# A change to a kernel

A Trainium2 kernel in raw Bass. Each change is traced through the code before it is run; then its result is given, and at the end why.

## The inputs

From the reference program:

~~~python
D_MODEL = 1024
BATCH = 1
SEQ = 1024
DEPTH = 1
GRID_W = 64
N_MEM = 256
HEAD_DIM = 64
NA_HEADS = 8
NA_WIDTH = NA_HEADS * HEAD_DIM
NA_KH = 8
NA_KW = 16
RW_HEADS = 4
RW_WIDTH = RW_HEADS * HEAD_DIM
RW_LORA_W = 64
RW_LORA_A = 64
RW_LORA_G = 128
RW_PROJ = 3 * RW_WIDTH + 2 * RW_LORA_W + 2 * RW_LORA_A + RW_LORA_G
MEM_HEADS = 4
MEM_WIDTH = MEM_HEADS * HEAD_DIM
D_MIX = NA_WIDTH + RW_WIDTH + MEM_WIDTH
P_IN = 3 * NA_WIDTH + RW_PROJ + MEM_WIDTH
MOE_GROUPS = 4
MOE_EXPERTS_PER_GROUP = 4
MOE_EXPERTS = MOE_GROUPS * MOE_EXPERTS_PER_GROUP
MOE_TOP_K = 2
MOE_D_FF = 512
MOE_BLOCK = 128
RMS_EPS = 1e-6
RW_GN_EPS = 64e-5
kernel_name = 'hybrid_natten_rwkv7_hmoe_encoder'
~~~

The reference program's inputs, by name, type and shape:

~~~text
x: float32 [1, 1024, 1024]
mem: float32 [1, 256, 1024]
attn_norm_w: float32 [1, 1024]
w_in: float32 [1, 1024, 2944]
na_q_norm_w: float32 [1, 64]
na_k_norm_w: float32 [1, 64]
na_rpb: float32 [1, 8, 15, 31]
rw_mu_prev: float32 [1, 1152]
rw_mu_next: float32 [1, 1152]
rw_w0: float32 [1, 2, 256]
rw_w2: float32 [1, 2, 64, 256]
rw_a0: float32 [1, 2, 256]
rw_a2: float32 [1, 2, 64, 256]
rw_g2: float32 [1, 128, 256]
rw_k_k: float32 [1, 256]
rw_k_a: float32 [1, 256]
rw_r_k: float32 [1, 4, 64]
rw_ln_w: float32 [1, 256]
rw_ln_b: float32 [1, 256]
mem_norm_w: float32 [1, 1024]
w_mem_kv: float32 [1, 1024, 512]
mem_q_norm_w: float32 [1, 64]
mem_k_norm_w: float32 [1, 64]
w_out: float32 [1, 1024, 1024]
ffn_norm_w: float32 [1, 1024]
moe_w_group: float32 [1, 1024, 4]
moe_b_group: float32 [1, 4]
moe_w_expert: float32 [1, 1024, 16]
moe_b_expert: float32 [1, 16]
moe_w_gate: float32 [1, 16, 1024, 512]
moe_w_up: float32 [1, 16, 1024, 512]
moe_w_down: float32 [1, 16, 512, 1024]
~~~

## The kernel

This version passes the check below. Parts that the changes do not touch are left out, as marked.

~~~python
from contextlib import ExitStack
import math
import concourse.bass as bass
from concourse import mybir
F32 = mybir.dt.float32
I32 = mybir.dt.int32
ALU = mybir.AluOpType
ACT = mybir.ActivationFunctionType
AX = mybir.AxisListType
ds = bass.ds
P = 128
D = 1024
KD = D // P
SEQ = 1024
TT = SEQ // P
NMEM = 256
HD = 64
GRID_W = 64
ROWS = SEQ // GRID_W
KH, KW = 8, 16
# ... lines 21 to 23 left out
C_Q, C_K, C_V, C_RW, C_MQ, C_ALL = 0, 4, 8, 12, 21, 23
RWC = C_MQ - C_RW
CHUNK = 64
NCH = SEQ // CHUNK
# ... lines 28 to 34 left out
DECAY = math.exp(-0.5)
# ... lines 36 to 42 left out
NPC = _n
# ... lines 44 to 54 left out
def counter(nc, stack, name):
    sem = stack.enter_context(nc.semaphore(name))
    nc.gpsimd.sem_inc(sem, ONE)
    return sem
def dma_counter(nc, stack, name):
    return stack.enter_context(nc.semaphore(name))
# ... lines 61 to 63 left out
S_R, S_K, S_V, S_LW, S_LA, S_LG = (C_RW + n for n in (0, 2, 4, 6, 7, 8))
S_BONUS = (S_R, S_R + 1)
UNITS = [(d, p) for d in range(2) for p in range(RW_PAIRS)]
HALVES = [(h, half) for h in range(2) for half in range(2)]
SIDE = 32
def step_chunk(i, d):
    return i if d == 0 else NCH - 1 - i
def norm_transpose(nc, s, src, tiles, dst, w_col, room, tag):
    with ExitStack() as c:
        xn = c.enter_context(nc.sbuf_tensor("nt_xn" + tag, [P, 2, D], F32))
        sq = c.enter_context(nc.sbuf_tensor("nt_sq" + tag, [P, D], F32))
        st = c.enter_context(nc.sbuf_tensor("nt_st" + tag, [P, 2, 4], F32))
        spare = c.enter_context(nc.sbuf_tensor("nt_spare" + tag, [P, 1], F32))
        ps = c.enter_context(nc.psum_tensor("nt_ps" + tag, [P, 2, KD, P], F32))
# ... lines 78 to 83 left out
        stored = counter(nc, c, "nt_stored" + tag)
# ... lines 85 to 140 left out
def memory_kv(nc, s):
    with ExitStack() as c:
        w = s.kv_w
        ps = c.enter_context(nc.psum_tensor("kv_ps", [P, 4, 512], F32))
# ... lines 145 to 170 left out
def bias_table(pool, s, filled, placed):
    rpb = s.inp["na_rpb"]
    row = 15 * GRID_W
    H = 2 * NA_PAIRS
# ... lines 175 to 181 left out
    for h in range(H):
        src = bass.AP(rpb.tensor, h * 15 * 31 + KW - 1 - KW // 2, [[0, 49], [31, 15], [1, KW]])
        pool.dma_start(spot(h, 8 * row, [[row + 1, 49], [GRID_W, 15], [1, KW]]), src).then_inc(placed, 16)
        n += 1
    for qc in [*range(8), *range(57, 64)]:
        cs = min(max(qc - KW // 2, 0), GRID_W - KW)
        src = bass.AP(rpb.tensor, cs - qc + KW - 1, [[15 * 31, H], [31, 15], [1, KW]])
        pool.dma_start(spot(0, qc * row + cs, [[GRID_W * row, H], [GRID_W, 15], [1, KW]]), src).then_inc(placed, 16)
        n += 1
    pool.wait_ge(placed, 16 * n)
ORDER = [S_LW, S_K, S_K + 1, S_LA, S_R, S_R + 1, S_LG, S_V, S_V + 1, *range(C_Q, C_Q + 4), *range(C_K, C_K + 4),
# ... lines 193 to 196 left out
def projection(nc, s):
    with ExitStack() as c:
        def sb(name, shape):
            return c.enter_context(nc.sbuf_tensor("pj_" + name, shape, F32))
# ... lines 201 to 207 stand in the diff
        ps = c.enter_context(nc.psum_tensor("pj_ps", [P, 2, 2, 512], F32))
        ps_n = c.enter_context(nc.psum_tensor("pj_ps_n", [P, SEQ], F32))
        ps_g = c.enter_context(nc.psum_tensor("pj_ps_g", [P, 2, 512], F32))
        loaded = [sem(f"loaded{u}") for u in range(2)]
        zeroed, filled, bias_filled, bias_placed, stored = sem("zeroed"), s.filled, s.bias_filled, s.bias_placed, s.unit_stored
        done, out0, rw_out, plain_out = (sem(n) for n in ("done", "out0", "rw_out", "plain_out"))
        squared, sum_ready, std_ready, normed, own = (sem(n) for n in ("squared", "sum", "std", "normed", "own"))
        prepared, tanh_in, sig_in = (sem(n) for n in ("prepared", "tanh_in", "sig_in"))
        round_done, taken, lora_in = (sem(n) for n in ("round_done", "taken", "lora_in"))
        kk_scaled, kk_squared, kk_rooted, kk_ready = (sem("kk_" + n) for n in ("scaled", "squared", "rooted", "ready"))
        cum_ready, exped, exped_part, scaled, kd_ready, bonus_ready, b_ready, unit_ready = (
            sem(n) for n in ("cum", "exped", "exped_part", "scaled", "kd", "bonus", "b", "unit_ready"))
        a_out, a_stored, a_in, finished, t_stored = (sem(n) for n in ("a_out", "a_stored", "a_in", "finished", "t_stored"))
# ... lines 221 to 225 left out
        dt = s.mixT[:, 3, :].rearrange("p (g j) -> p g j", j=SIDE)
        zero = s.proj[:, 0, :]
        w2, a2, g2 = (s.proj[:, 2, n * 256:(n + 1) * 256] for n in range(3))
        kk_sq = [s.proj[:, S_V + p, :] for p in range(RW_PAIRS)]
        key_sum = [s.proj[:, 3, :], s.proj[:, S_LG, :]]
        lw = [s.proj[:, C_V + d, :] for d in range(2)]
# ... lines 232 to 238 stand in the diff
        ti = [square(s.proj[:, S_LA, :]), square(spare_unit[:, SEQ:2 * SEQ])]
        tmp = s.proj[:, S_LG, :]
        tanh_lw, sig_lg = s.proj[:, S_LW, :], s.proj[:, S_LG, :]
        memory_k = s.mkT[:, :, :].rearrange("p a n -> p (a n)")
        def chunks(ap):
            return ap.rearrange("p (c t) -> p c t", t=CHUNK)
        def kk(p):
            return s.mixT[:, 6 + p, :]
        def item(t):
            if t == 1:
                return 0, memory_k, s.par("mk_w", 1)
            if FIRST_NORMED <= t < FIRST_NORMED + 10:
                n = t - FIRST_NORMED
                return 1 + n, s.proj[:, ORDER[t - 1], :], (qw[:, 0:1] if n < 4 else s.par("nak_w", 1) if n < 8 else qw[:, 1:2])
            return None
        @block.gpsimd
        def _(pool):
# ... lines 256 to 259 left out
            bias_table(pool, s, bias_filled, bias_placed)
            pool.wait_ge(filled, 16 * (NBLK - SURE))
            for p in range(RW_PAIRS):
                pool.wait_ge(kk_ready, p + 1)
# ... lines 264 to 289 stand in the diff
                    sp.wait_ge(stored[0], 32)
                sp.dma_start(dst.rearrange("p i j -> p (i j)"), s.a_dram[p]).then_inc(a_in, 16)
            def store_inverses(p):
                sp.wait_ge(finished, p + 1)
                for d, src in enumerate((ti[p], am[p])):
                    sp.dma_start(s.t_dram[p, d * 64:(d + 1) * 64], src[d * 64:(d + 1) * 64, :, :].rearrange("p i j -> p (i j)")).then_inc(t_stored, 16)
            for t, col in enumerate(ORDER):
                if t >= 2:
                    sp.wait_ge(done, 2 * (t - 1))
                sp.dma_start(w[:, t % 2, :, :], w_in[:, :, col * P:(col + 1) * P]).then_inc(loaded[t % 2], 16)
                if t == 1:
# ... lines 301 to 307 stand in the diff
            for p in range(RW_PAIRS):
                store_inverses(p)
            sp.wait_ge(t_stored, 64)
        @block.tensor
        def _(pe):
            rounds = 0
            def begin():
                nonlocal rounds
                if rounds:
                    pe.wait_ge(taken, rounds)
                rounds += 1
            def lora(lhsT, rhs):
                begin()
                for half in range(2):
                    mm = pe.matmul(ps_g[:, half, :], lhsT, rhs[:, half * 512:(half + 1) * 512], start=True, stop=True)
                mm.then_inc(round_done, 1)
            def decay(d, p):
                lora(w2[d * HD:(d + 1) * HD, p * P:(p + 1) * P], tanh_lw[d * HD:(d + 1) * HD, :])
            def rate(d, p):
                lora(a2[d * HD:(d + 1) * HD, p * P:(p + 1) * P], s.proj[d * HD:(d + 1) * HD, S_LA, :])
# ... lines 328 to 344 stand in the diff
                for k in range(8):
                    tok = slice((part * 8 + k) * CHUNK, (part * 8 + k + 1) * CHUNK)
                    for h in range(2):
                        p0, p1 = h * HD, (h + 1) * HD
                        mm = pe.matmul(ps_g[p0:p1, h, k * HD:(k + 1) * HD], s.proj[p0:p1, S_V + p, tok], s.ident[p0:p1, p0:p1], start=True, stop=True)
                mm.then_inc(round_done, 1)
            for t in range(C_ALL):
# ... lines 352 to 356 left out
                for half in range(2):
# ... lines 358 to 369 left out
                    now = 2 * t + half + 1
# ... lines 371 to 379 left out
                    if now in (9, 10):
                        rate(now - 9, 0)
                    if now == 13:
                        pe.wait_ge(cum_ready, 1)
                    if now == 14:
                        pe.wait_ge(exped, 2)
                    if now in (13, 14):
                        decay(now - 13, 1)
                    if now in (15, 16):
                        pe.wait_ge(b_ready, now - 14)
# ... lines 390 to 410 stand in the diff
                act.wait_ge(round_done, (7 if p else 1) + d)
                act.activation(lw[d].rearrange("p (a n) -> p a n", a=2), ps_g[:, :, :], ACT.Sigmoid, bias=s.par("w0", 4)[:, 2 * d + p:2 * d + p + 1])\
                    .then_inc(taken, 1)
            def rate(d, p):
                act.wait_ge(round_done, (9 if p else 5) + d)
                act.activation(a[d].rearrange("p (a n) -> p a n", a=2), ps_g[:, :, :], ACT.Sigmoid, bias=s.par("a0", 4)[:, 2 * d + p:2 * d + p + 1])\
                    .then_inc(taken, 1)
            def exponents(d, p):
# ... lines 419 to 426 stand in the diff
            def key_square(p):
                act.wait_ge(kk_scaled, p + 1)
                act.activation(kk_sq[p], kk(p), ACT.Square).then_inc(kk_squared, 1)
            def key_root(p):
# ... lines 431 to 440 stand in the diff
                o.then_inc(taken, 1)
            for t, col in enumerate(ORDER):
                if item(t) is not None:
# ... lines 444 to 450 left out
                if t == 2:
                    key_square(0)
                    exponents(0, 0)
# ... lines 454 to 462 stand in the diff
                    ln = rows.shape[1]
                    act.wait_ge(sum_ready, n + 1)
                    if n:
                        act.wait_ge(normed, n)
                    act.activation(std[:, 0:ln], ps_n[:, 0:ln], ACT.Sqrt, bias=s.eps, scale=1.0 / HD).then_inc(std_ready, 1)
                if t == 1:
                    decay(0, 0)
                if t == 4:
                    rate(0, 0)
                if t == 6:
# ... lines 473 to 484 stand in the diff
                    act.wait_ge(prepared, 1)
                    act.activation(s.proj[:, col, :], both, ACT.Copy, scale=keep[:, col - C_RW:col - C_RW + 1]).then_inc(out0, 1)
                else:
# ... lines 488 to 499 left out
                if t == 6:
                    decay(1, 1)
                    act.wait_ge(rw_out, 7)
# ... lines 503 to 514 stand in the diff
            def then(ins):
                nonlocal count
                count += 1
                ins.then_inc(own, 1)
                dve.wait_ge(own, count)
            def shifted(t):
                n = ORDER[t] - C_RW
                src, dst = ps[:, t % 2, :, :].rearrange("p a b -> p (a b)"), s.proj[:, ORDER[t], :]
                dve.wait_ge(out0, t + 1)
                then(dve.scalar_tensor_tensor(out=dst[:, 1:], in0=src[:, :-1], scalar=s.par("mu_p", RWC)[:, n:n + 1], in1=dst[:, 1:],
                                              op0=ALU.mult, op1=ALU.add))
                dve.scalar_tensor_tensor(out=dst[:, :-1], in0=src[:, 1:], scalar=s.par("mu_n", RWC)[:, n:n + 1], in1=dst[:, :-1],
                                         op0=ALU.mult, op1=ALU.add).then_inc(rw_out, 1)
            def normalise(t):
                n, rows, weight = item(t)
                ln = rows.shape[1]
                dve.wait_ge(std_ready, n + 1)
                then(dve.reciprocal(std[:, 0:ln], std[:, 0:ln]))
                dve.scalar_tensor_tensor(out=rows, in0=rows, scalar=weight, in1=std[:, 0:ln], op0=ALU.mult, op1=ALU.mult).then_inc(normed, 1)
            def scale_key(p):
                dve.wait_ge(rw_out, 2 + p)
                dve.tensor_scalar(kk(p), s.proj[:, S_K + p, :], s.par("k_k", 2)[:, p:p + 1], None, ALU.mult).then_inc(kk_scaled, 1)
            def key_direction(p):
                dve.wait_ge(taken, 3 + p)
                then(dve.tensor_scalar(kk_sq[p], kk_sq[p], 1e-12, None, ALU.max))
                then(dve.reciprocal(kk_sq[p], kk_sq[p]))
                dve.tensor_tensor(kk(p), kk(p), kk_sq[p], ALU.mult).then_inc(kk_ready, 1)
# ... lines 542 to 588 stand in the diff
            def invert_rows(p, rows):
                for i in rows:
                    tm = tmp[:, 0:i * i].rearrange("p (c j) -> p c j", j=i)
                    then(dve.tensor_tensor(tm, am[p][:, i:i + 1, 0:i].to_broadcast([P, i, i]), ti[p][:, 0:i, 0:i], ALU.mult))
                    then(dve.tensor_reduce(ti[p][:, 0:i, i], tm, AX.X, ALU.add))
            def finish(p):
                dve.tensor_copy(am[p][64:128, :, :], ti[p][64:128, :, :].rearrange("p i j -> p j i")).then_inc(finished, 1)
            for n, name in enumerate(("naq_w", "mq_w")):
                then(dve.tensor_scalar(qw[:, n:n + 1], s.par(name, 1), HD ** -0.5, None, ALU.mult))
            then(dve.tensor_tensor(keep[:, :], s.par("mu_p", RWC), s.par("mu_n", RWC), ALU.add))
            dve.tensor_scalar(keep[:, :], keep[:, :], -1.0, 1.0, ALU.mult, ALU.add).then_inc(prepared, 1)
# ... lines 600 to 608 left out
            cumulate(1, 0)
# ... lines 610 to 615 left out
            for d in range(2):
                update_key(d, 0)
            sum_keys(0)
# ... lines 619 to 659 stand in the diff
    pairs = MEM_PAIRS if memory else NA_PAIRS
    nk = NMEM if memory else KH * GRID_W
    kt = nk // P
# ... lines 663 to 666 left out
    with ExitStack() as c:
        def sb(name, shape):
            return c.enter_context(nc.sbuf_tensor(f"at{tag}_{name}", shape, F32))
        def sem(name):
            return counter(nc, c, f"at{tag}_{name}")
# ... lines 672 to 685 left out
        zeroed, q_ready, v_copied, v_turned, v_ready = (sem(n) for n in ("zeroed", "q", "vcopy", "vturn", "vready"))
        bias_in = [sem(f"bias{u}") for u in range(2)]
        scored, biased, exped, inv_sum, normed = (sem(n) for n in ("scored", "biased", "exped", "invsum", "normed"))
        turned, pt_ready, summed, stored = (sem(n) for n in ("turned", "pt", "summed", "stored"))
# ... lines 690 to 695 left out
        def lay_out(eng, j):
            for h in range(2):
                p0, p1 = h * HD, (h + 1) * HD
# ... lines 699 to 718 left out
        def _(pe):
            def body(j, i, u):
                pe.wait_ge(q_ready, j * 2 + 2 + ONE)
                def turn_values():
                    pe.wait_ge(v_copied, j + 1 + ONE)
                    for b in range(vb):
                        pe.wait_ge(v_ready, j * vb + max(b - 1, 0) + ONE)
                        for m in range(4 * b, min(4 * b + 4, nv)):
                            mm = pe.transpose(ps_v[:, b % 2, (m % 4) * P:(m % 4 + 1) * P], vst[:, m * HD:m * HD + P], s.ident)
                        mm.then_inc(v_turned, 1)
# ... lines 729 to 759 left out
        def _(dve):
# ... lines 761 to 767 left out
            def body(j, i, u):
                if not memory:
                    dve.wait_ge(bias_in[u], i * 16 + 16 + ONE)
                for r in range(G + 4):
# ... lines 772 to 785 left out
                    if r >= 4:
                        q = r - 4
                        dve.wait_ge(summed, j * G + q + 1 + ONE)
                        for h in range(2):
                            p0, p1 = h * HD, (h + 1) * HD
                            o = dve.tensor_copy(s.mixT[p0:p1, ds(j + c_mix, 1), q * HD:(q + 1) * HD],
                                                ps_o[p0:p1, q % 2, p0:p1].unsqueeze(1))
                        o.then_inc(stored, 1)
            each_pair(dve, body)
        @block.scalar
        def _(act):
            def body(j, i, u):
                if not memory:
                    act.wait_ge(v_turned, j * vb + ONE)
                    act.activation(vst[:, :].unsqueeze(1), s.proj[:, ds(j + C_V, 1), :], ACT.Copy).then_inc(v_copied, 1)
# ... lines 801 to 819 left out
def scan(nc, s):
    NU = len(UNITS)
    with ExitStack() as c:
        def sb(name, shape):
            return c.enter_context(nc.sbuf_tensor("sc_" + name, shape, F32))
        def sem(name):
# ... lines 826 to 833 stand in the diff
        lm = sb("lm", [P, NU, 512])
        btv = sb("btv", [P, NU, 256])
        wu = sb("wu", [P, NU, 4, HD])
# ... lines 837 to 843 stand in the diff
        w_sum, w_out, first_sum, first_out, low_sum, low_out, u_sum, u_out, y_sum, y_out, s_out = (
            sem(n) for n in ("w_sum", "w_out", "first_sum", "first_out", "low_sum", "low_out", "u_sum", "u_out", "y_sum", "y_out", "s_out"))
        nc.all_engine_barrier()
        block = c.enter_context(nc.Block())
        def matrix(d, h, chunk, half):
            return ((d * 2 + h) * NCH + chunk) * 2 + half
        @block.sync
# ... lines 851 to 866 stand in the diff
                if i >= 4:
                    sp.wait_ge(u_sum, NU * (i - 3))
                for q, (h, half) in enumerate(HALVES):
                    for d in range(2):
                        src = bass.AP(s.t_dram.tensor, matrix(d, h, step_chunk(i, d), half) * SIDE * SIDE,
                                      [[SIDE, SIDE], [P * SIDE * SIDE, 2], [1, SIDE]])
                        sp.dma_start(ring[q * SIDE:(q + 1) * SIDE, i % 4, 2 * d:2 * d + 2, q * SIDE:(q + 1) * SIDE], src).then_inc(ring_in[i % 4], 16)
            for i in range(NCH):
                load_units(i)
# ... lines 876 to 912 stand in the diff
                    if n == 0:
                        pe.wait_ge(ring_in[i % 4], 128 * (i // 4 + 1))
                    pe.wait_ge(w_out, at + 1)
                    pe.matmul(ps[:, n, 1, 256:320], t_inv[:, n, :], wu[:, n, 0, :], start=True, stop=True).then_inc(first_sum, 1)
                for n in range(NU):
                    at = i * NU + n
                    pe.wait_ge(first_out, at + 1)
                    pe.matmul(ps[:, n, 1, 320:384], lm[:, n, 0:P], wu[:, n, 1, :], start=True, stop=True).then_inc(low_sum, 1)
                for n in range(NU):
                    at = i * NU + n
                    pe.wait_ge(low_out, at + 1)
                    pe.matmul(ps[:, n, 1, 384:448], t_inv[:, n, :], wu[:, n, 2, :], start=True, stop=True).then_inc(u_sum, 1)
                for n, (d, p) in enumerate(UNITS):
                    at = i * NU + n
                    v = vt[:, p, step_chunk(i, d), :]
                    pe.wait_ge(u_out, at + 1)
# ... lines 929 to 935 stand in the diff
        def _(dve):
            dve.memset(st[:, :, :], 0.0).then_inc(s_out, NU)
            for i in range(NCH):
                for n, (d, p) in enumerate(UNITS):
                    at = i * NU + n
                    dve.wait_ge(prods, at + 1)
                    dve.tensor_tensor(lm[:, n, :].rearrange("p (f h c) -> p f h c", f=4, h=2),
                                      ps[:, n, 0, 0:256].rearrange("p (f c) -> p f c", f=4).unsqueeze(2).to_broadcast([P, 4, 2, HD]),
                                      s.l_mask[d].rearrange("p (f h c) -> p f h c", f=4, h=2), ALU.mult).then_inc(masked, 1)
                for n in range(NU):
                    at = i * NU + n
                    dve.wait_ge(low_sum, at + 1)
                    dve.tensor_tensor(wu[:, n, 2, :], ps[:, n, 1, 320:384], wu[:, n, 0, :], ALU.add).then_inc(low_out, 1)
                for n, (d, p) in enumerate(UNITS):
                    at, ch = i * NU + n, step_chunk(i, d)
                    dve.wait_ge(y_sum, at + 1)
                    dve.wait_ge(pre_scaled, at + 1)
                    dve.scalar_tensor_tensor(out=st[:, n, :], in0=ps[:, n, 1, 448:512], scalar=s.ec[:, n, ch:ch + 1], in1=stp[:, n, :],
                                             op0=ALU.mult, op1=ALU.add).then_inc(s_out, 1)
                    if i < NCH // 2:
                        dve.tensor_copy(yb[:, p, ch, :], ps[:, n, 0, 320:384]).then_inc(y_out, 1)
                    else:
                        dve.tensor_tensor(yb[:, p, ch, :], ps[:, n, 0, 320:384], yb[:, p, ch, :], ALU.add).then_inc(y_out, 1)
        @block.scalar
        def _(act):
            for i in range(NCH):
                for n, (d, p) in enumerate(UNITS):
                    at, ch = i * NU + n, step_chunk(i, d)
                    act.wait_ge(prods, at + 1)
                    act.activation(btv[:, n, :], ps[:, n, 1, 0:256], ACT.Copy).then_inc(sides, 1)
                    act.wait_ge(s_out, at + 1)
                    act.activation(stp[:, n, :], st[:, n, :], ACT.Copy, scale=s.ec[:, n, ch:ch + 1]).then_inc(pre_scaled, 1)
                for n in range(NU):
                    act.wait_ge(w_sum, i * NU + n + 1)
                    act.activation(wu[:, n, 0, :], ps[:, n, 0, 256:320], ACT.Copy).then_inc(w_out, 1)
                for n in range(NU):
                    act.wait_ge(first_sum, i * NU + n + 1)
                    act.activation(wu[:, n, 1, :], ps[:, n, 1, 256:320], ACT.Copy, scale=-1.0).then_inc(first_out, 1)
# ... lines 974 to 982 left out
        mm = pe.matmul(s.ps_out[:, t % 2, half * 512:(half + 1) * 512], s.mixT[:, k, t * P:(t + 1) * P],
                       s.w_out[:, k, half * 512:(half + 1) * 512], start=(k == ATTENTION[0]), stop=(k == RWKV[-1]))
    return mm
def rwkv_out(nc, s):
    with ExitStack() as c:
        def sem(name):
            return c.enter_context(nc.semaphore("ro_" + name))
        yt = c.enter_context(nc.sbuf_tensor("ro_yt", [P, RW_PAIRS, SEQ], F32))
        py = s.ps_out
        pn = c.enter_context(nc.psum_tensor("ro_pn", [P, SEQ], F32))
        pb = c.enter_context(nc.psum_tensor("ro_pb", [P, SEQ], F32))
        packed = [sem("packed0"), sem("packed1")]
        turned, stored, meaned, centred, squared, spread, rooted, bonus, with_v, steps = (
# ... lines 996 to 1001 left out
        def pack(eng, p):
            for h in range(2):
                p0, p1 = h * HD, (h + 1) * HD
# ... lines 1005 to 1052 left out
        def _(dve):
# ... lines 1054 to 1062 left out
            def finish(p, half):
                cols = slice(half * 512, (half + 1) * 512)
                n = (2 * p + half) * 3
                dve.wait_ge(rooted, p + 1)
                dve.reciprocal(root[:, p, cols], root[:, p, cols]).then_inc(steps, 1)
                dve.wait_ge(steps, n + 1)
                dve.scalar_tensor_tensor(out=yt[:, p, cols], in0=yt[:, p, cols], scalar=s.par("ln_w", 2)[:, p:p + 1],
                                         in1=root[:, p, cols], op0=ALU.mult, op1=ALU.mult).then_inc(steps, 1)
                dve.wait_ge(steps, n + 2)
                dve.wait_ge(with_v, p + 1)
                dve.scalar_tensor_tensor(out=yt[:, p, cols], in0=yt[:, p, cols], scalar=s.par("ln_b", 2)[:, p:p + 1],
                                         in1=s.proj[:, S_V + p, cols], op0=ALU.add, op1=ALU.add).then_inc(steps, 1)
                dve.wait_ge(steps, n + 3)
                dve.tensor_tensor(s.mixT[:, 4 + p, cols], yt[:, p, cols], s.mixT[:, 4 + p, cols], ALU.mult)
# ... lines 1077 to 1085 left out
def out_projection_router(nc, s):
    with ExitStack() as c:
        def sb(name, shape):
            return c.enter_context(nc.sbuf_tensor("op_" + name, shape, F32))
        def sem(name):
            return c.enter_context(nc.semaphore("op_" + name))
# ... lines 1092 to 1096 left out
        st = sb("st", [P, 2, 4])
        pt = c.enter_context(nc.psum_tensor("op_pt", [P, KD, P], F32))
# ... lines 1099 to 1187 left out
def routing(nc, s):
    with ExitStack() as c:
        def sb(name, shape, dt=F32):
            return c.enter_context(nc.sbuf_tensor("rt_" + name, shape, dt))
        def sem(name):
            return counter(nc, c, "rt_" + name)
# ... lines 1194 to 1210 left out
        ps = c.enter_context(nc.psum_tensor("rt_ps", [P, 2, 512], F32))
# ... lines 1212 to 1315 left out
def experts(nc, s):
    with ExitStack() as c:
        def sb(name, shape, dt=F32):
            return c.enter_context(nc.sbuf_tensor("ex_" + name, shape, dt))
        def sem(name):
            return counter(nc, c, "ex_" + name)
# ... lines 1322 to 1331 left out
        pt = c.enter_context(nc.psum_tensor("ex_pt", [P, 2, 512], F32))
# ... lines 1333 to 1335 left out
        py = c.enter_context(nc.psum_tensor("ex_py", [P, 2, 512], F32))
# ... lines 1337 to 1375 left out
        def _(pool):
            tok = s.tok_dram.rearrange("(b p) o -> b p o", p=P)
# ... lines 1378 to 1509 left out
def hybrid_layer(nc, inp, consts, params, out):
# ... lines 1511 to 1518 left out
    s.p_dram = dram("products", (4, NCH, P, 4 * CHUNK))
# ... lines 1520 to 1523 left out
    par = top.enter_context(nc.sbuf_tensor("par", [P, NPC], F32))
    s.par = lambda name, n: par[:, PCOL[name]:PCOL[name] + n]
    def const(name):
        return cst[:, CCOL[name]:CCOL[name] + CCOLS[name]]
    s.ident, s.pair_ones, s.ones, s.before, s.fold = (const(n) for n in ("ident", "pair_ones", "ones", "before", "fold"))
    s.eps, s.gn_eps, s.iota, s.blk128, s.token = (const(n) for n in ("eps", "gn_eps", "iota", "blk128", "token"))
    s.l_mask = [const("l_mask_f"), const("l_mask_b")]
    s.below = const("below")
    with top:
        params_in = top.enter_context(nc.semaphore("params_in"))
        s.kv_loaded = top.enter_context(nc.semaphore("kv_loaded"))
        s.filled, s.bias_filled, s.bias_placed = (top.enter_context(nc.semaphore(n)) for n in ("filled", "bias_filled", "bias_placed"))
        s.unit_stored = [top.enter_context(nc.semaphore(f"unit_stored{d}")) for d in range(2)]
# ... lines 1537 to 1545 left out
        s.proj = top.enter_context(nc.sbuf_tensor("proj", [P, C_ALL, SEQ], F32))
# ... lines 1547 to 1562 left out
        with ExitStack() as c_mix:
            scan(nc, s)
            s.w_out = c_mix.enter_context(nc.sbuf_tensor("w_out", [P, KD, D], F32))
# ... lines 1566 to 1583 left out
def constants(np):
# ... lines 1585 to 1597 left out
    for name, before in (("f", lambda a, b: a < b), ("b", lambda a, b: a > b)):
        strict, incl = same & before(i, j), same & (before(i, j) | (i == j))
# ... lines 1600 to 1607 left out
def kernel(**inputs):
# ... lines 1609 to 1630 left out
    consts, par = give("consts", constants(_np)), give("params", params)
# ... lines 1632 to 1635 left out
~~~

## The check

Each version is built for the chip and then run in the instruction-level simulator with its race detector on. The run must end, and the outputs must be finite and agree with the reference within bounds. A version can fail by a data race, a semaphore race, a deadlock, NaN or inf, wrong values, a read of memory that it has not written, or a refusal by the build. The simulator fills memory that was never written with NaN and refuses most reads of bytes that still belong to an earlier tile.

## Change 1, to the kernel above

~~~diff
--- before.py
+++ after.py
@@ -201,7 +201,7 @@
         def sem(name):
             return c.enter_context(nc.semaphore("pj_" + name))
         w = sb("w", [P, 2, KD, P])
-        unit = [sb(f"unit{d}", [P, SEQ, 4]) for d in range(2)]
+        unit = [sb(f"unit{d}", [P, NCH, 4, CHUNK]) for d in range(2)]
         qw = sb("qw", [P, 2])
         spare = sb("spare", [P, 1])
         keep = sb("keep", [P, RWC])
@@ -232,7 +232,7 @@
         a = [s.proj[:, C_V + 2 + d, :] for d in range(2)]
         cum = [s.proj[:, C_MQ + d, :] for d in range(2)]
         vt = s.proj[:, S_K:S_K + 2, :].rearrange("p n (c v) -> p n c v", v=HD)
-        spare_unit = unit[0][:, :, :].rearrange("p t f -> p (t f)")
+        spare_unit = unit[0][:, :, :, :].rearrange("p c f t -> p (c f t)")
         def square(ap):
             return ap.rearrange("p (i j) -> p i j", j=SIDE)
         am = [square(s.proj[:, S_LW, :]), square(spare_unit[:, 0:SEQ])]
@@ -264,26 +264,26 @@
                 for d in range(2):
                     pool.wait_ge(taken, (9 if p else 5) + d)
                     if p:
-                        pool.wait_ge(round_done, 12 + 2 * d)
+                        pool.wait_ge(round_done, 11 + d)
                         pool.wait_ge(stored[d], 16)
-                    pool.tensor_tensor(unit[d][:, :, 2], kk(p), a[d], ALU.mult).then_inc(b_ready, 1)
+                    pool.tensor_tensor(unit[d][:, :, 2, :], chunks(kk(p)), chunks(a[d]), ALU.mult).then_inc(b_ready, 1)
                 for d in range(2):
                     j = 2 * p + d
                     pool.wait_ge(b_ready, j + 1)
                     pool.wait_ge(exped, j + 1)
                     pool.wait_ge(bonus_ready, p + 1)
                     for f in (2, 3):
-                        pool.tensor_tensor(unit[d][:, :, f], unit[d][:, :, f], cum[d], ALU.mult).then_inc(unit_ready, 1)
+                        pool.tensor_tensor(unit[d][:, :, f, :], unit[d][:, :, f, :], chunks(cum[d]), ALU.mult).then_inc(unit_ready, 1)
                     pool.wait_ge(unit_ready, 2 * j + 2)
                     pool.wait_ge(scaled, 2 * j + 2)
-                    pool.dma_start(s.p_dram[2 * d + p].rearrange("c p k -> p c k"), unit[d][:, :, :].rearrange("p (c t) f -> p c (t f)", t=CHUNK))\
+                    pool.dma_start(s.p_dram[2 * d + p].rearrange("c p k -> p c k"), unit[d][:, :, :, :].rearrange("p c f t -> p c (f t)"))\
                         .then_inc(stored[d], 16)
             for d in range(2):
                 pool.wait_ge(stored[d], 32)
         @block.sync
         def _(sp):
             def through_dram(p, dst):
-                sp.wait_ge(a_out, 16 * (p + 1))
+                sp.wait_ge(a_out, 8 * (p + 1))
                 sp.dma_start(bass.AP(s.a_dram.tensor, p * P * SIDE * SIDE, [[SIDE, P], [4 * SIDE * SIDE, 32], [1, SIDE]]), dt).then_inc(a_stored, 16)
                 sp.wait_ge(a_stored, 16 * (p + 1))
                 if p:
@@ -301,7 +301,7 @@
                     sp.dma_start(w2, s.inp["rw_w2"].rearrange("d k n -> (d k) n")).then_inc(lora_in, 16)
                     sp.dma_start(a2, s.inp["rw_a2"].rearrange("d k n -> (d k) n")).then_inc(lora_in, 16)
                     sp.dma_start(g2, s.inp["rw_g2"]).then_inc(lora_in, 16)
-                if t == 12:
+                if t == 10:
                     through_dram(0, am[0])
                 if t == 18:
                     through_dram(1, am[1])
@@ -328,17 +328,18 @@
             def key_sums(p):
                 pe.wait_ge(kk_squared, p + 1)
                 lora(s.pair_ones, kk_sq[p])
-            def couplings(d, p, part):
+            def couplings(d, p):
                 j = 2 * p + d
                 pe.wait_ge(unit_ready, 2 * j + 2)
                 pe.wait_ge(scaled, 2 * j + 2)
                 begin()
-                for k in range(4):
-                    tok = slice((part * 4 + k) * P, (part * 4 + k + 1) * P)
+                left, right = (0, 2) if d == 0 else (2, 0)
+                for ch in range(NCH):
+                    q0, q1 = ch % 2 * CHUNK, (ch % 2 + 1) * CHUNK
                     for h in range(2):
                         p0, p1 = h * HD, (h + 1) * HD
-                        left, right = (0, 2) if d == 0 else (2, 0)
-                        mm = pe.matmul(ps_g[:, h, k * P:(k + 1) * P], unit[d][p0:p1, tok, left], unit[d][p0:p1, tok, right], start=True, stop=True)
+                        mm = pe.matmul(ps_g[q0:q1, h, ch // 2 * CHUNK:(ch // 2 + 1) * CHUNK], unit[d][p0:p1, ch, left, :], unit[d][p0:p1, ch, right, :],
+                                       start=True, stop=True)
                 mm.then_inc(round_done, 1)
             def turn_values(p, part):
                 begin()
@@ -390,21 +391,17 @@
                         pe.wait_ge(kd_ready, now - 14)
                         rate(now - 15, 1)
                     if now in (17, 18):
-                        couplings(0, 0, now - 17)
+                        couplings(now - 17, 0)
+                    if now == 19:
+                        pe.wait_ge(sig_in, 1)
                     if now in (19, 20):
-                        couplings(1, 0, now - 19)
-                    if now == 21:
-                        pe.wait_ge(sig_in, 1)
+                        lora(g2[:, (now - 19) * P:(now - 18) * P], sig_lg)
                     if now in (21, 22):
-                        lora(g2[:, (now - 21) * P:(now - 20) * P], sig_lg)
-                    if now in (23, 24):
-                        turn_values(0, now - 23)
-                    if now in (31, 32):
-                        couplings(0, 1, now - 31)
-                    if now in (33, 34):
-                        couplings(1, 1, now - 33)
-                    if now in (35, 36):
-                        turn_values(1, now - 35)
+                        turn_values(0, now - 21)
+                    if now in (32, 33):
+                        couplings(now - 32, 1)
+                    if now in (34, 35):
+                        turn_values(1, now - 34)
         @block.scalar
         def _(act):
             def decay(d, p):
@@ -419,8 +416,8 @@
                 n = 2 * d + p
                 act.wait_ge(cum_ready, 2 * p + d + 1)
                 incl = lw[d] if d else cum[d]
-                act.activation(unit[d][:, :, 0], unit[d][:, :, 0], ACT.Exp, scale=-DECAY)
-                act.activation(unit[d][:, :, 1], incl, ACT.Exp, scale=-DECAY)
+                act.activation(unit[d][:, :, 0, :], unit[d][:, :, 0, :], ACT.Exp, scale=-DECAY)
+                act.activation(unit[d][:, :, 1, :], chunks(incl), ACT.Exp, scale=-DECAY)
                 act.activation(s.ec[:, n, :], chunks(cum[d])[:, :, CHUNK - 1], ACT.Exp, scale=-DECAY).then_inc(exped_part, 1)
                 act.wait_ge(exped_part, 2 * p + d + 1)
                 act.activation(cum[d], incl, ACT.Exp, scale=DECAY).then_inc(exped, 1)
@@ -431,10 +428,10 @@
                 act.wait_ge(round_done, 3 + p)
                 act.activation(kk_sq[p].rearrange("p (a n) -> p a n", a=2), ps_g[:, :, :], ACT.Sqrt).then_inc(taken, 1)
             def gate(p):
-                act.wait_ge(round_done, 15 + p)
+                act.wait_ge(round_done, 13 + p)
                 act.activation(s.mixT[:, 4 + p, :].rearrange("p (a n) -> p a n", a=2), ps_g[:, :, :], ACT.Copy).then_inc(taken, 1)
             def values(p, part):
-                act.wait_ge(round_done, (23 if p else 17) + part)
+                act.wait_ge(round_done, (19 if p else 15) + part)
                 for h in range(2):
                     p0, p1 = h * HD, (h + 1) * HD
                     o = act.activation(vt[p0:p1, p, part * 8:(part + 1) * 8, :].rearrange("p c v -> p (c v)"), ps_g[p0:p1, h, :], ACT.Copy)
@@ -454,9 +451,9 @@
                 if t == 3:
                     key_square(1)
                     exponents(1, 0)
+                if t == 10:
+                    exponents(0, 1)
                 if t == 11:
-                    exponents(0, 1)
-                if t == 12:
                     exponents(1, 1)
                 if item(t) is not None:
                     n, rows, _ = item(t)
@@ -473,12 +470,12 @@
                     decay(0, 1)
                 if t == 7:
                     rate(0, 1)
+                if t == 9:
+                    gate(0)
                 if t == 10:
-                    gate(0)
-                if t == 11:
                     values(0, 0)
                 if t == 17:
-                    values(1, 0)
+                    values(1, 1)
                 act.wait_ge(done, 2 * t + 2)
                 both = ps[:, t % 2, :, :].rearrange("p a b -> p (a b)")
                 if t < RW_TILES:
@@ -503,12 +500,12 @@
                     act.activation(sig_lg, sig_lg, ACT.Sigmoid).then_inc(sig_in, 1)
                 if t == 7:
                     rate(1, 1)
+                if t == 9:
+                    gate(1)
                 if t == 10:
-                    gate(1)
-                if t == 11:
                     values(0, 1)
-                if t == 17:
-                    values(1, 1)
+                if t == 16:
+                    values(1, 0)
         @block.vector
         def _(dve):
             count = 0
@@ -542,47 +539,47 @@
             def cumulate(d, p):
                 dve.wait_ge(taken, (7 if p else 1) + d)
                 if p:
-                    dve.wait_ge(round_done, 12 + 2 * d)
+                    dve.wait_ge(round_done, 11 + d)
                     dve.wait_ge(stored[d], 16)
                 then(dve.tensor_tensor_scan(cum[d], go, lw[d], 0.0, ALU.mult, ALU.add))
                 if d == 0:
-                    dve.tensor_tensor(unit[d][:, :, 0], cum[d], lw[d], ALU.subtract).then_inc(cum_ready, 1)
+                    dve.tensor_tensor(unit[d][:, :, 0, :], chunks(cum[d]), chunks(lw[d]), ALU.subtract).then_inc(cum_ready, 1)
                 else:
                     total = chunks(cum[d])[:, :, CHUNK - 1:CHUNK].to_broadcast([P, NCH, CHUNK])
-                    then(dve.tensor_tensor(unit[d][:, :, 0].rearrange("p (c t) -> p c t", t=CHUNK), total, chunks(cum[d]), ALU.subtract))
-                    dve.tensor_tensor(lw[d], unit[d][:, :, 0], lw[d], ALU.add).then_inc(cum_ready, 1)
+                    then(dve.tensor_tensor(unit[d][:, :, 0, :], total, chunks(cum[d]), ALU.subtract))
+                    dve.tensor_tensor(chunks(lw[d]), unit[d][:, :, 0, :], chunks(lw[d]), ALU.add).then_inc(cum_ready, 1)
             def scale_products(d, p):
                 dve.wait_ge(exped, 2 * p + d + 1)
                 dve.wait_ge(kk_ready, p + 1)
                 dve.wait_ge(rw_out, 5 + p)
-                dve.tensor_tensor(unit[d][:, :, 0], unit[d][:, :, 0], kk(p), ALU.mult).then_inc(scaled, 1)
-                dve.tensor_tensor(unit[d][:, :, 1], unit[d][:, :, 1], s.proj[:, S_R + p, :], ALU.mult).then_inc(scaled, 1)
+                dve.tensor_tensor(unit[d][:, :, 0, :], unit[d][:, :, 0, :], chunks(kk(p)), ALU.mult).then_inc(scaled, 1)
+                dve.tensor_tensor(unit[d][:, :, 1, :], unit[d][:, :, 1, :], chunks(s.proj[:, S_R + p, :]), ALU.mult).then_inc(scaled, 1)
             def update_key(d, p):
                 dve.wait_ge(taken, (9 if p else 5) + d)
-                then(dve.tensor_scalar(unit[d][:, :, 3], a[d], 1.0, s.par("k_a", 2)[:, p:p + 1], ALU.subtract, ALU.mult))
-                dve.scalar_tensor_tensor(out=unit[d][:, :, 3], in0=unit[d][:, :, 3], scalar=1.0, in1=s.proj[:, S_K + p, :],
+                then(dve.tensor_scalar(unit[d][:, :, 3, :], chunks(a[d]), 1.0, s.par("k_a", 2)[:, p:p + 1], ALU.subtract, ALU.mult))
+                dve.scalar_tensor_tensor(out=unit[d][:, :, 3, :], in0=unit[d][:, :, 3, :], scalar=1.0, in1=chunks(s.proj[:, S_K + p, :]),
                                          op0=ALU.add, op1=ALU.mult).then_inc(kd_ready, 1)
             def sum_keys(p):
                 dve.wait_ge(kd_ready, 2 * p + 2)
                 dve.wait_ge(scaled, 4 * p + 4)
-                then(dve.tensor_tensor(key_sum[p], unit[0][:, :, 3], unit[1][:, :, 3], ALU.add))
+                then(dve.tensor_tensor(chunks(key_sum[p]), unit[0][:, :, 3, :], unit[1][:, :, 3, :], ALU.add))
                 dve.scalar_tensor_tensor(out=s.proj[:, S_R + p, :], in0=key_sum[p], scalar=s.par("r_k", 2)[:, p:p + 1],
                                          in1=s.proj[:, S_R + p, :], op0=ALU.mult, op1=ALU.mult).then_inc(bonus_ready, 1)
-            def mask(d, p, part):
-                rounds = (18 if p else 10) + 2 * d + part
-                dve.wait_ge(round_done, rounds + 1)
-                if p and d == 0 and part == 0:
+            def mask(d, p):
+                dve.wait_ge(round_done, (17 if p else 11) + d)
+                if p and d == 0:
                     dve.wait_ge(a_stored, 16)
                 for q in range(4):
                     p0, p1 = q * SIDE, (q + 1) * SIDE
-                    out = dt[p0:p1, d * 16:(d + 1) * 16, :].rearrange("p (h k) j -> p h k j", h=2)[:, :, part * 4:(part + 1) * 4, :]
-                    src = ps_g[p0:p1, :, :].rearrange("p h (k c) -> p h k c", c=P)[:, :, :, p0:p1]
-                    below = s.below[p0:p1, :].unsqueeze(1).unsqueeze(1).to_broadcast([SIDE, 2, 4, SIDE])
+                    out = dt[p0:p1, d * 16:(d + 1) * 16, :].rearrange("p (h k) j -> p h k j", h=2)
+                    src = ps_g[p0:p1, :, :].rearrange("p h (k c) -> p h k c", c=CHUNK)[:, :, :, q % 2 * SIDE:(q % 2 + 1) * SIDE]
+                    below = s.below[p0:p1, :].unsqueeze(1).unsqueeze(1).to_broadcast([SIDE, 2, 8, SIDE])
                     dve.tensor_tensor(out, src, below, ALU.mult).then_inc(a_out, 1)
-                dve.wait_ge(a_out, 16 * p + 8 * d + 4 * part + 4)
+                dve.wait_ge(a_out, 8 * p + 4 * d + 4)
                 dve.sem_inc(taken, 1)
             def identity(p):
                 flat = ti[p].rearrange("p i j -> p (i j)")
+                dve.wait_ge(round_done, 14)
                 then(dve.memset(flat, 0.0))
                 then(dve.memset(flat[:, 0:SIDE * SIDE:SIDE + 1], 1.0))
                 dve.wait_ge(a_in, 16 * (p + 1))
@@ -619,41 +616,39 @@
             shifted(5)
             shifted(6)
             shifted(7)
-            mask(0, 0, 0)
+            mask(0, 0)
+            cumulate(0, 1)
+            mask(1, 0)
             shifted(8)
-            mask(0, 0, 1)
-            mask(1, 0, 0)
-            mask(1, 0, 1)
-            cumulate(0, 1)
+            cumulate(1, 1)
+            identity(0)
+            invert_rows(0, range(1, 14))
             normalise(10)
-            cumulate(1, 1)
-            normalise(11)
             scale_products(0, 1)
             update_key(0, 1)
-            normalise(12)
+            normalise(11)
             scale_products(1, 1)
             update_key(1, 1)
             sum_keys(1)
-            identity(0)
+            normalise(12)
+            invert_rows(0, range(14, 19))
             normalise(13)
-            invert_rows(0, range(1, 12))
+            invert_rows(0, range(19, 23))
             normalise(14)
-            invert_rows(0, range(12, 17))
+            invert_rows(0, range(23, 27))
             normalise(15)
-            mask(0, 1, 0)
-            mask(0, 1, 1)
+            invert_rows(0, range(27, 30))
             normalise(16)
-            mask(1, 1, 0)
-            mask(1, 1, 1)
+            mask(0, 1)
+            mask(1, 1)
+            invert_rows(0, range(30, 32))
+            finish(0)
             normalise(17)
-            invert_rows(0, range(17, 21))
+            identity(1)
             normalise(18)
-            invert_rows(0, range(21, 25))
+            invert_rows(1, range(1, 17))
             normalise(19)
-            invert_rows(0, range(25, 32))
-            finish(0)
-            identity(1)
-            invert_rows(1, range(1, 32))
+            invert_rows(1, range(17, 32))
             finish(1)
 def attention(nc, s, memory):
     tag = "m" if memory else "n"
@@ -826,8 +821,8 @@
             return c.enter_context(nc.semaphore("sc_" + name))
         def tiles(first, count):
             return s.proj[:, first:first + count, :].rearrange("p a t -> p (a t)")
-        bd = tiles(4, 6).rearrange("p (u n h c) -> p u n h c", u=3, n=NU, h=2)
-        kr = sb("kr", [P, 3, NU, 4 * CHUNK])
+        bd = tiles(4, 4).rearrange("p (u n f c) -> p u n f c", u=2, n=NU, f=4)
+        unit = tiles(8, 3).rearrange("p (u n f t) -> p u n f t", u=3, n=NU, f=4)
         ring = tiles(S_LG, 2).rearrange("p (u n c) -> p u n c", u=4, n=NU)
         vt = s.proj[:, S_K:S_K + 2, :].rearrange("p n (c v) -> p n c v", v=HD)
         yb = s.proj[:, S_LW:S_LW + 2, :].rearrange("p n (c v) -> p n c v", v=HD)
@@ -837,7 +832,7 @@
         st = sb("st", [P, NU, HD])
         stp = sb("stp", [P, NU, HD])
         ps = c.enter_context(nc.psum_tensor("sc_ps", [P, NU, 2, 512], F32))
-        ring_zeroed, bd_zeroed = sem("ring_zeroed"), sem("bd_zeroed")
+        ring_zeroed, bd_zeroed, packed = sem("ring_zeroed"), sem("bd_zeroed"), sem("packed")
         ring_in = [sem(f"ring_in{u}") for u in range(4)]
         unit_in = [sem(f"unit_in{u}") for u in range(3)]
         prods, masked, sides, pre_scaled = (sem(n) for n in ("products", "masked", "sides", "pre_scaled"))
@@ -851,16 +846,11 @@
         def _(sp):
             def load_units(i):
                 if i >= 3:
-                    sp.wait_ge(y_sum, NU * (i - 2))
+                    sp.wait_ge(prods, NU * (i - 2))
                 for d in range(2):
-                    at = (2 * d * NCH + step_chunk(i, d)) * P * 4 * CHUNK
-                    pair = [NCH * P * 4 * CHUNK, 2]
-                    for h in range(2):
-                        src = bass.AP(s.p_dram.tensor, at + h * HD * 4 * CHUNK, [[4 * CHUNK, HD], pair, [1, 4 * CHUNK]])
-                        sp.dma_start(bd[h * HD:(h + 1) * HD, i % 3, 2 * d:2 * d + 2, h, :], src)\
-                          .then_inc(unit_in[i % 3], 16)
-                    src = bass.AP(s.p_dram.tensor, at, [[4 * CHUNK, P], pair, [1, 4 * CHUNK]])
-                    sp.dma_start(kr[:, i % 3, 2 * d:2 * d + 2, :], src).then_inc(unit_in[i % 3], 16)
+                    src = bass.AP(s.p_dram.tensor, (2 * d * NCH + step_chunk(i, d)) * P * 4 * CHUNK,
+                                  [[4 * CHUNK, P], [NCH * P * 4 * CHUNK, 2], [1, 4 * CHUNK]])
+                    sp.dma_start(unit[:, i % 3, 2 * d:2 * d + 2, :, :].rearrange("p n f t -> p n (f t)"), src).then_inc(unit_in[i % 3], 16)
             def load_inverses(i):
                 if i == 0:
                     sp.wait_ge(ring_zeroed, 1)
@@ -876,37 +866,38 @@
                 load_inverses(i)
         @block.gpsimd
         def _(pool):
+            for u in range(2):
+                pool.memset(bd[:, u, :, :, :], 0.0).then_inc(bd_zeroed, 1)
             pool.memset(ring, 0.0).then_inc(ring_zeroed, 1)
-            pool.wait_ge(ring_zeroed, 1)
-            for u in range(3):
-                for h in range(2):
-                    pool.memset(bd[h * HD:(h + 1) * HD, u, :, 1 - h, :], 0.0).then_inc(bd_zeroed, 1)
-                    pool.wait_ge(bd_zeroed, 2 * u + h + 1)
+            pool.wait_ge(bd_zeroed, 2)
+            for i in range(NCH):
+                pool.wait_ge(unit_in[i % 3], 32 * (i // 3 + 1))
+                for n in range(NU):
+                    if i >= 2:
+                        pool.wait_ge(y_sum, (i - 2) * NU + n + 1)
+                    for h in range(2):
+                        p0, p1 = h * HD, (h + 1) * HD
+                        pool.tensor_copy(bd[p0:p1, i % 2, n, :, p0:p1], unit[p0:p1, i % 3, n, :, :]).then_inc(packed, 1)
             pool.memset(both_directions(s), 0.0)
         @block.tensor
         def _(pe):
             for i in range(NCH):
-                t_inv = ring[:, i % 4]
-                def block_diagonal(n, f):
-                    return bd[:, i % 3, n, :, :].rearrange("p h (t f) -> p f (h t)", f=4)[:, f, :]
+                b, t_inv = bd[:, i % 2], ring[:, i % 4]
                 for n, (d, p) in enumerate(UNITS):
                     at = i * NU + n
-                    if n == 0:
-                        pe.wait_ge(unit_in[i % 3], 96 * (i // 3 + 1))
-                        if i < 3:
-                            pe.wait_ge(bd_zeroed, 2 * i + 2)
+                    pe.wait_ge(packed, 2 * (at + 1))
                     if i:
                         pe.wait_ge(y_out, at - NU + 1)
-                    key_read = kr[:, i % 3, n, :].rearrange("p (t f) -> p f t", f=4)[:, 0:2, :]
-                    pe.matmul(ps[:, n, 0, 0:128].rearrange("p (f t) -> p f t", f=2), block_diagonal(n, 2), key_read, start=True, stop=True)
-                    pe.matmul(ps[:, n, 0, 128:256].rearrange("p (f t) -> p f t", f=2), block_diagonal(n, 3), key_read, start=True, stop=True)
-                    pe.transpose(ps[:, n, 1, 0:P], block_diagonal(n, 2), s.ident)
-                    pe.transpose(ps[:, n, 1, P:2 * P], block_diagonal(n, 3), s.ident).then_inc(prods, 1)
+                    key_read = unit[:, i % 3, n, 0:2, :]
+                    pe.matmul(ps[:, n, 0, 0:128].rearrange("p (f t) -> p f t", f=2), b[:, n, 2, :], key_read, start=True, stop=True)
+                    pe.matmul(ps[:, n, 0, 128:256].rearrange("p (f t) -> p f t", f=2), b[:, n, 3, :], key_read, start=True, stop=True)
+                    pe.transpose(ps[:, n, 1, 0:P], b[:, n, 2, :], s.ident)
+                    pe.transpose(ps[:, n, 1, P:2 * P], b[:, n, 3, :], s.ident).then_inc(prods, 1)
                 for n, (d, p) in enumerate(UNITS):
                     at = i * NU + n
                     pe.wait_ge(masked, at + 1)
                     pe.wait_ge(s_out, at + 1)
-                    pe.matmul(ps[:, n, 0, 256:320], block_diagonal(n, 0), st[:, n, :], start=True, stop=False)
+                    pe.matmul(ps[:, n, 0, 256:320], b[:, n, 0, :], st[:, n, :], start=True, stop=False)
                     pe.matmul(ps[:, n, 0, 256:320], lm[:, n, 256:384], vt[:, p, step_chunk(i, d), :], start=False, stop=True).then_inc(w_sum, 1)
                 for n in range(NU):
                     at = i * NU + n
@@ -929,7 +920,7 @@
                     pe.wait_ge(sides, at + 1)
                     pe.matmul(ps[:, n, 1, 448:512], btv[:, n, 0:P], wu[:, n, 3, :], start=True, stop=False)
                     pe.matmul(ps[:, n, 1, 448:512], btv[:, n, P:2 * P], v, start=False, stop=True)
-                    pe.matmul(ps[:, n, 0, 320:384], block_diagonal(n, 1), st[:, n, :], start=True, stop=False)
+                    pe.matmul(ps[:, n, 0, 320:384], b[:, n, 1, :], st[:, n, :], start=True, stop=False)
                     pe.matmul(ps[:, n, 0, 320:384], lm[:, n, P:2 * P], wu[:, n, 3, :], start=False, stop=False)
                     pe.matmul(ps[:, n, 0, 320:384], lm[:, n, 384:512], v, start=False, stop=True).then_inc(y_sum, 1)
         @block.vector
~~~

### Trace

1. Hunks in order.
   - `unit` becomes `[P, NCH, 4, CHUNK]`, and `spare_unit` is flattened the same way.
   - Pool: round waits become `11 + d`, with chunked views and a new `p_dram` layout.
   - SP: `a_out` threshold 8 per pair; `through_dram(0)` moves from t 12 to t 10.
   - PE: one `couplings` round per (d, p) in `ps_g`, with new `now` slots.
   - ACT: chunked views, round numbers for `gate` and `values`, new t slots.
   - DVE: chunked views, one `mask` per (d, p), a `round_done` wait in `identity`, and a reordered main sequence.
   - `scan`: `bd` is proj tiles 4..7, `unit` is tiles 8..10, new `packed` semaphore; Pool builds the block diagonals.

2. Sizes. `unit` holds 16*4*64 = 4096 floats per partition, as 1024*4 did. In `scan`, `bd` is 2*4*4*128 = 4096 floats = 4 tiles and `unit` is 3*4*4*64 = 3072 = 3 tiles. Both fit, and `kr` is removed, so space shrinks.

3. Rounds by hand. decay 1,2; key sums 3,4; rate 5,6; decay 7,8; rate 9,10. Couplings p=0 are 11,12; gates 13,14; values 15,16; couplings p=1 17,18; values 19,20. `mask` waits `(17 if p else 11) + d`, `gate` `13 + p`, `values` `(19 if p else 15) + part`. All agree. `begin` waits on `taken` at the previous round, so the single `ps_g` has one user at a time.

4. Couplings shape. Chunk `ch` writes partitions `q0:q1` and columns `ch // 2 * 64`, and head h takes bank h: 8*64 = 512 floats, one bank. Each output is a complete `start=True, stop=True` product with nothing left to accumulate, so clearing bits does no harm. `mask` takes columns `q % 2 * SIDE` of the 64-wide block, the diagonal 32x32 block for partitions q*32. The `(h k)` order still has 8 k per head, so `dt` is laid out as before. `a_out` gains 4 per mask and 8 per pair; the waits 4, 8, 12, 16 match.

5. Does the early `through_dram(0)` at t=10 stall SP? It needs `a_out` 8, from `mask(1, 0)` after round 12 at now=18 (t=8). Weights through t=10 are already issued. DVE reaches it after `mask(0, 0)` and `cumulate(0, 1)`; the latter waits for `stored[0]` 16, which Pool supplies independently. `am[0]` is tile S_LW, last read by decay rounds 7,8, earlier on PE than round 12. No stall and no overlap.

6. Early `identity(0)`. `ti[0]` is tile S_LA, read by rates 9,10; `tmp` is tile S_LG, read by gate rounds 13,14. The added `dve.wait_ge(round_done, 14)` covers both. `key_sum[1]` also sits in S_LG, but `sum_keys(1)` lies between complete `invert_rows` ranges, and `normalise(12)` passes an `own` wait before the next range.

7. Is there a cycle near now=33? `couplings(1, 1)` waits `taken` 17, from `mask(0, 1)`, which now follows `normalise(16)`. That needs the PE sum for item 16, issued somewhere in t=16. The deciding PE lines are left out. If the sum comes in half 0 before the `now` tests, nothing cycles; the old order only proved it came before the now=34 calls. This remains open.

8. Early `identity(1)`. `ti[1]` is `spare_unit[:, SEQ:2 * SEQ]`, that is floats 1024..2047 of `unit[0]`, chunks 4..7. Before any wait other than round 14, `identity(1)` runs `then(dve.memset(flat, 0.0))`. The last readers of those bytes are PE in `couplings(0, 1)` and Pool's DMA of `unit[0]` to `s.p_dram[1]` for p=1. PE is closed: DVE's `mask(0, 1)` waited `round_done` 17.

9. Who tells DVE that this DMA has finished reading? Its completion raises `stored[0]` to 32. The DVE waits printed are `dve.wait_ge(stored[d], 16)` only, which is the p=0 store. `couplings(0, 1)` waits `unit_ready` 6 and `scaled` 6, both reached before the DMA is issued. `couplings(1, 1)` waits `unit_ready` 8, from Pool multiplies issued after the DMA; issue is not completion, and the Trainium skill's page "DMA: Bandwidth & Descriptors" says only the full semaphore increment shows a transfer done. The `a_in` wait that would imply it, through SP's wait for `stored[0]` 32, comes after both memsets.

10. How was it ordered before? SP at t=18 runs `through_dram(1, am[1])`, waits `stored[0]` 32, and only then issues the weights for t=19. PE's t=19 work follows those weights, and so can item 19's sum, ACT's `std_ready` and DVE's `normalise(19)`. The old `identity(1)` stood after `normalise(19)`. The new sequence is `finish(0)`, `normalise(17)`, `identity(1)`, `normalise(18)`. Item 17 needs only the weights of t=17, issued before SP reaches the `stored[0]` wait. That chain is gone and no printed line replaces it. Some ACT lines are left out, but none printed before item 17 waits for 32.

11. Are the bytes truly shared? The store reads all of `unit[0][:, :, :, :]`, chunks 4..7 included, on all 128 partitions, and the memset writes them. A slow store would send zeros and ones into `p_dram`. This is an unordered SBUF read against a write.

12. Scan. `unit_in` gains 32 per load, matching `32 * (i // 3 + 1)`. Slot reuse waits `prods` NU*(i-2), after PE's `key_read`; the copies precede that through `packed`. `bd` slot i%2 waits `y_sum` (i-2)*NU+n+1, the last reader two steps back. `packed` 2*(at+1) counts two head copies. The zero quarters come from memsets guarded by `bd_zeroed` 2. Copies read and write SBUF, legal on Pool. At i=0, 1, 2 and 15 the counts hold.

13. Weighing. Layout, round numbering and scan close. The possible cycle of step 7 would come first but rests on unseen lines. The memset of `ti[1]` against the second store of `unit[0]` follows from printed lines on every schedule, so the race detector is expected to report a data race there.

Verdict before the run: it fails with a data race (chance of passing: 14 in 100).

### Result

The version failed with a data race.

~~~text
RaceCondition: Single-core race (core 0)
WRITE(pj_unit0) without proper synchronization with prior op READ(pj_unit0) that updates unit_stored0 to 32, but this WRITE only waited on unit_stored0 >= 16. The prior op is SDMA packets on SWDGE queue 0 (qPoolDynamic) engines 0,1,2,3,4,5,6,7,8,9,10,11,12,13,14,15 (#48 on engine 0).
Prior Instruction I-597 :  PL DMACopy wait:S[pj_scaled]>=6 out=[dt.float32@products_set+524288:[[256, 128], [32768, 16], [1, 256]]] in=[dt.float32@pj_unit0_set:[[4096, 128], [256, 16], [1, 256]]] queue=qPoolDynamic mode=Copy oob_is_err=True cce_op=AluOpType.bypass single_packet=False ant_dge_precooked=False  update:S[unit_stored0]+=16
Current Instruction I-1916 : DVE Memset wait:S[pj_round_done]>=14 out=[dt.float32@pj_unit0_set+1024:[[4096, 128], [1, 1024]]] mode=Const constant=0  update:S[pj_own]++1
~~~

## Trying a fix

Step 9 found this fault. I-1916 is the memset of `ti[1]` in `identity(1)`, at offset 1024 of `pj_unit0`; it waits `pj_round_done` 14. I-597 is Pool's second store of `unit[0]`, which raises `unit_stored0` to 32. DVE had waited only for 16, so that memset needs the wait for 32.

~~~diff
--- before.py
+++ after.py
@@ -581,4 +581,6 @@
                 flat = ti[p].rearrange("p i j -> p (i j)")
                 dve.wait_ge(round_done, 14)
+                if p:
+                    dve.wait_ge(stored[0], 32)
                 then(dve.memset(flat, 0.0))
                 then(dve.memset(flat[:, 0:SIDE * SIDE:SIDE + 1], 1.0))
~~~

The full count 32 puts both stores of `unit[0]` before the memsets of `ti[1]`. No cycle arises: Pool's store needs `scaled` 6, `bonus_ready` 2, `exped` 3 and its own multiplies, whose DVE parts precede `identity(1)`. DVE had reached this memset, which speaks against the cycle of step 7. No space is added. The remaining risk is a fault hidden later, mainly in `scan`, where Pool's last memset of `both_directions(s)` covers unprinted bytes. Chance of passing: 77 in 100.

The patched version failed with a data race.

~~~text
RaceCondition: Serialization hazard (Pool instruction with Q7 core 4 writing SBUF partitions 64-79 then Pool instruction with Q7 core 0 writing SBUF partitions 64-79): the earlier instruction is Pool instruction #79 and engine Pool is only synchronized with Pool instructions through #78 when the current instruction issues; two Q7 cores both reading, or both writing, the same 16 SBUF partitions at the same time can corrupt data and hang the Pool engine (seen on trn2 hardware). Make the Pool engine wait for the earlier instruction's completion before it issues the current one.
Earlier instruction:
I-5274 :  PL Memset out=[dt.float32@proj_set+20480:[[23552, 128], [1, 2048]]] mode=Const constant=0  update:S[sc_ring_zeroed]++1
Current instruction:
[cut]
~~~

### A second try, on top of the first

The first fault is gone; another that it hid now shows. I-5274 is Pool's memset of `ring`: offset 20480 is tile 20, and it raises `sc_ring_zeroed`. Its core 4 writes partitions 64-79. The current instruction is cut, but the next printed Pool write from partition 64 is the `h == 1` copy into `bd`, whose core 0 writes the same partitions. Change 1 dropped Pool's wait on `ring_zeroed`; `bd_zeroed` 2 covers only the two earlier memsets. So Pool needs that wait back before its copies. The same slip stands at the loop's end: the last `h == 1` copy precedes the memset of `both_directions(s)`, likely over all partitions. `packed` must reach 2 * NU * NCH there. That memset now follows the copies while PE may still read `unit` and `bd`; since its bytes are unprinted, it also waits for the last `y_sum`.

~~~diff
--- before.py
+++ after.py
@@ -873,4 +873,5 @@
             pool.memset(ring, 0.0).then_inc(ring_zeroed, 1)
             pool.wait_ge(bd_zeroed, 2)
+            pool.wait_ge(ring_zeroed, 1)
             for i in range(NCH):
                 pool.wait_ge(unit_in[i % 3], 32 * (i // 3 + 1))
@@ -881,4 +882,6 @@
                         p0, p1 = h * HD, (h + 1) * HD
                         pool.tensor_copy(bd[p0:p1, i % 2, n, :, p0:p1], unit[p0:p1, i % 3, n, :, :]).then_inc(packed, 1)
+            pool.wait_ge(packed, 2 * NU * NCH)
+            pool.wait_ge(y_sum, NU * NCH)
             pool.memset(both_directions(s), 0.0)
         @block.tensor
~~~

Both handovers between full-width memsets and half-width copies are now closed. `packed` ends at 2 * 4 * 16 = 128 and `y_sum` at 64, so both waits can be met; PE needs nothing from Pool after the last copy. Consecutive `h == 1` copies keep one core per partition group. No space is added. The risk left is an unprinted user of the cleared bytes, or a later fault in `scan` that has not run yet. Chance of passing: 80 in 100.

The patched version passed the check.

The pass confirms the wait for 32, and in `scan` the three new Pool waits together; the patched version was not run on a chip. `ring_zeroed` 1 orders the first copies. The last `y_sum` already implies `packed` 128, so one of the two end waits is redundant. The `y_sum` wait rests on a guess about unprinted bytes and gives up overlap of the last memset with PE's final products. No message reports a fault at the loop's end, and the partitions that the last memset covers are not printed, so the need for a wait there is inferred.

## Why change 1 failed

The rule for the first race is from the Trainium skill's "DMA: Bandwidth & Descriptors": only the full increment shows a transfer done. Before the change, `identity(1)` stood after `normalise(19)`, and the order likely came through SP's wait before the t=19 weights, then PE and ACT, partly on left-out lines. A chip also lacks the order, so a late store could send zeros and ones to `p_dram`; not run.

The second fault has its own rule. In a Pool compute instruction the Q7 cores are counted from the start partition of the operand, so a full-width memset and a copy that starts at partition 64 give the same 16 partitions to different cores. Two cores both writing them at once can corrupt data and hang Pool, even where the bytes differ. Before the change, Pool waited for `ring_zeroed` 1 before its first half-width memset and for `bd_zeroed` after each one, so the memset of `both_directions(s)` was ordered too.

The trace in hindsight. The forecast of a data race was right. Steps 8 to 10 decided it: the bytes of `ti[1]`, the waits that stop at 16, and the lost chain through SP before the t=19 weights. The first run stopped before it could test step 12. The first try's run then showed that `scan` did not close as step 13 had weighed it: step 12 called the copies legal on Pool and counted the semaphores, but did not ask which Q7 core serves which partitions. Step 7 left a possible cycle near now=33 open because PE lines are left out; the first run reached the memset in `identity(1)`, after `normalise(16)`, `mask(1, 1)` and `normalise(17)`, and the patched version ran to its end, so that cycle did not occur. Step 10's account of the old protection rested partly on left-out PE and ACT lines.

To carry over. When work that reuses a buffer as scratch is moved earlier, list every reader of the old contents, outgoing DMAs included, and check that the writing engine waits, directly or through a chain, for the last store's full count (32 here, not 16). Where Pool compute instructions start at different partitions, also check whether two different Q7 cores both read, or both write, the same 16 partitions; if they do, the later instruction must be issued after a wait for the earlier one's completion or an explicit drain (a draining barrier included), even when their bytes differ. The `h == 0` and `h == 1` copies share no partitions and need no such wait between them.
